# A change to a kernel

A Trainium2 kernel in Tile. Each change is traced through the code before it is run; then its result is given, and at the end why.

## The inputs

From the reference program:

~~~python
D_MODEL = 1024
BATCH = 1
SEQ = 512
DEPTH = 1
CHUNK = 64
Q_BLOCK = 128
PLE_DIM = 256
D_MIX = D_MODEL
D_ATTN = D_MIX // 2
D_CONV = D_MIX - D_ATTN
N_HEADS_A = 4
HEAD_DIM_V = D_ATTN // N_HEADS_A
HEAD_DIM_QK = HEAD_DIM_V // 2
CONV_WIDTH = 3
N_IN_PARTS = 8
D_IN = 4 * D_ATTN + 4 * D_CONV
EPS = 1e-6
SUBLN_EPS = 1e-5
DEPTH_2 = 2
N_MIXERS = 2
FOURIER_GROUPS = 4
FOURIER_GROUP_DIM = D_MODEL // FOURIER_GROUPS
RET_HEADS = 4
RET_QK_DIM = D_MODEL // RET_HEADS
RET_V_DIM = 2 * RET_QK_DIM
RET_CHUNK = 128
ROPE_BASE = 10000.0
D_FF = -(-8 * D_MODEL // (3 * 256)) * 256
_drawn_inputs = setup_inputs
def setup_inputs(seed=0):
    out = dict(first_inputs(seed))
    for name, value in second_inputs(seed + 1).items():
        if name != "x":
            out[name + "_2"] = value
    return out
def setup_inputs(seed=0):
    import zlib
    import numpy as np
    out = dict(_drawn_inputs(seed))
    spreads = {}
    factors = {'lambda_k1': 4.164,
     'lambda_q2': 4.39,
     'subln_gain': 6.354,
     'post_norm_gain': 4.275,
     'ple_norm_gain': 7.597,
     'b_ada_2': 5.312,
     'norm_mix_g_2': 44.333,
     'norm_ffn_g_2': 8.0,
     'final_norm_g_2': 8.049,
     'b_ada_final_2': 4.289}
    for name, (base, spread) in spreads.items():
        noise = np.random.default_rng([zlib.crc32(name.encode()), seed]).standard_normal(out[name].shape)
        drawn = base * np.exp(spread * noise) if base else spread * noise
        out[name] = __import__('jax').numpy.asarray(drawn.astype(out[name].dtype))
    for name, factor in factors.items():
        out[name] = (out[name] * factor).astype(out[name].dtype)
    return out
~~~

## The kernel

This version passes the check below. Parts that the changes do not touch are left out, as marked.

~~~python
import math
import numpy as np
import concourse.bacc as bacc
import concourse.bass as bass
import concourse.tile as tile
from concourse import mybir
from concourse.bass_utils import run_bass_kernel_spmd
F32 = mybir.dt.float32
R = mybir.dt.float32r
BF = mybir.dt.bfloat16
AF = mybir.ActivationFunctionType
ALU = mybir.AluOpType
AXX = mybir.AxisListType.X
D = 1024
T = 512
KD = 8
FT = 22
NEG = -3.0e38
VEC_SIZES = [
    ("pre", 8), ("post", 8), ("pleg", 8), ("subln", 1), ("conv", 12), ("bada", 112),
    ("nmix", 16), ("nffn", 16), ("nfin", 8), ("mask", 1), ("nmask", 1),
]
VEC = {}
# ... lines 24 to 27 left out
NVEC = _o
N_ADA = 112
N_CHUNK = 2 + 32 + 8 + 8 + 3 + 8 + 44 + 22 + 48 + 16 + 44 + 22
FOUR_FIRST = 2 + 32 + 8 + 8 + 3
FOUR = range(FOUR_FIRST, FOUR_FIRST + 8)
class Prog:
    def __init__(self, nc, tc, io, pools):
        self.nc, self.tc, self.io = nc, tc, io
        self.sb, self.tp, self.sp, self.cp, self.pp = pools
        self.n = 0
        self.plan = []
        self.pos = 0
        self.raw = {}
        self.wt = {}
        self.n_dma = 0
        self.n_prep = 0
        self.ahead = 4
        self.cur = -1
        self.hold = False
        self.raw_ahead = 3
        self.ada_dma = 0
        self.ada_done = 0
        self.ada_raw = {}
        self.ada_credit = 0.0
        self.ada_rate = 0.0
        self.ada_limit = N_ADA
    def name(self, s):
        self.n += 1
        return f"{s}{self.n}"
    def big(self, shape=(128, 2, 512), dt=F32, name="b"):
        return self.sb.tile(list(shape), dt, tag="b", name=self.name(name))
    def tmp(self, shape=(128, 512), dt=F32, name="t"):
        return self.tp.tile(list(shape), dt, tag="t", name=self.name(name))
    def small(self, w, name="s"):
        return self.sp.tile([128, w], F32, tag="s", name=self.name(name))
    def const(self, shape, name, dt=F32):
        return self.cp.tile(list(shape), dt, tag=name, name=name)
    def bank(self, name="ps"):
        return self.pp.tile([128, 512], F32, tag="ps", name=self.name(name))
    def dma_to(self, upto):
        nc = self.nc
        while self.n_dma < min(upto, N_CHUNK):
            t = self.big((128, 1024), F32, "raw")
            nc.sync.dma_start(t, self.io["ws"][self.n_dma])
            self.raw[self.n_dma] = t
            self.n_dma += 1
    def prep(self):
        nc = self.nc
        c = self.n_prep
        self.dma_to(c + 1)
        raw = self.raw.pop(c)
        if c in FOUR:
            comb = self.big((128, 4, 2, 128), F32, "comb")
            rv = raw.rearrange("p (g a c) -> p g a c", g=4, a=2)
            nc.vector.scalar_tensor_tensor(
                comb[:, :, 0, :], rv[:, :, 1, :], self.vec("mask", 0), rv[:, :, 0, :], ALU.mult, ALU.add)
            nc.vector.scalar_tensor_tensor(
                comb[:, :, 1, :], rv[:, :, 0, :], self.vec("nmask", 0), rv[:, :, 1, :], ALU.mult, ALU.add)
            raw = comb.rearrange("p g a c -> p (g a c)")
        H = self.big((128, 1024), R, "wh")
        L = self.big((128, 1024), R, "wl")
        nc.scalar.copy(H, raw)
        nc.vector.tensor_tensor(L, raw, H.bitcast(F32), op=ALU.subtract)
        self.wt[c] = (H, L)
        self.n_prep += 1
        self.dma_to(c + 1 + self.raw_ahead)
    def touch(self, c):
        self.cur = c
        while self.n_prep <= c:
            self.prep()
        self.wt.pop(c - 6, None)
        if not self.hold:
            self.tick()
    def tick(self):
        if self.n_prep < min(self.cur + 1 + self.ahead, N_CHUNK):
            self.prep()
        self.ada_credit += self.ada_rate
        while self.ada_credit >= 1.0:
            self.ada_credit -= 1.0
            self.ada_step()
    def block(self, key, width=1):
        c, b = divmod(self.pos, 8)
        assert b + width <= 8
        if b == 0:
            self.touch(c)
        for i in range(width):
            self.plan.append(key + (i,) if width > 1 else key)
        self.pos += width
        H, L = self.wt[c]
        s = slice(b * 128, (b + width) * 128)
        return H[:, s], L[:, s]
    def pad_chunk(self):
        while self.pos % 8:
            self.plan.append(None)
            self.pos += 1
    def ada_load(self, upto):
        while self.ada_dma < min(upto, N_ADA):
            t = self.big((128, 1024), F32, "ada")
            self.nc.sync.dma_start(t, self.io["wada"][self.ada_dma])
            self.ada_raw[self.ada_dma] = t
            self.ada_dma += 1
    def ada_step(self):
        n = self.ada_done
        if n >= self.ada_limit:
            return
        self.ada_load(n + 1)
        junk = self.tmp((128, 1024), BF, "junk")
        self.nc.vector.tensor_tensor_reduce(
            out=junk, in0=self.ada_raw.pop(n), in1=self.cact, scale=1.0, scalar=0.0,
            op0=ALU.mult, op1=ALU.add, accum_out=self.mod[:, n:n + 1])
        self.ada_done += 1
        self.ada_load(min(n + 3, self.ada_limit))
    def ada_need(self, upto):
        while self.ada_done < upto:
            self.ada_step()
    def mod_bias(self, a, b):
        self.ada_need(b)
        self.nc.vector.tensor_tensor(self.mod[:, a:b], self.mod[:, a:b], self.vecs[:, VEC["bada"] + a:VEC["bada"] + b], op=ALU.add)
    def mod_gain(self, name, sc, gain):
        g = self.const((128, 8), name)
        self.nc.vector.scalar_tensor_tensor(g, self.mod[:, sc:sc + 8], 1.0, gain, ALU.add, ALU.mult)
        return g
    def vec(self, name, i):
        o = VEC[name] + i
        return self.vecs[:, o:o + 1]
    def mm3(self, ps, w, r, first, last):
        te = self.nc.tensor
        te.matmul(ps, w[0], r[0], start=first, stop=False)
        te.matmul(ps, w[0], r[1], start=False, stop=False)
        te.matmul(ps, w[1], r[0], start=False, stop=last)
    def split(self, H, L, src, scale=None):
        nc = self.nc
        if scale is None:
            nc.scalar.copy(H, src)
            nc.vector.tensor_tensor(L, src, H.bitcast(F32), op=ALU.subtract)
        else:
            nc.scalar.mul(H, src, scale)
            nc.vector.scalar_tensor_tensor(L, src, scale, H.bitcast(F32), ALU.mult, ALU.subtract)
    def hl(self, t, sl=slice(None)):
        return t[:, 0, sl], t[:, 1, sl]
    def rstd(self, out, parts, dim, eps):
# ... lines 169 to 171 left out
        ps = self.bank("st")
# ... lines 173 to 178 left out
        nc.scalar.activation(out, pv, AF.Sqrt, bias=eps, scale=1.0 / dim)
        nc.vector.reciprocal(out, out)
    def gemm_group(self, name, ms, ks, rhs, nk=None):
        ps = {m: self.bank() for m in ms}
        nk = len(ks)
        for i, k in enumerate(ks):
            for m in ms:
                w = self.block((name, k, m))
                self.mm3(ps[m], w, rhs(k), i == 0, i == nk - 1)
        return ps
    def gemm_tile(self, name, m, ks, rhs):
        ps = self.bank()
        nk = len(ks)
        for i, k in enumerate(ks):
            w = self.block((name, k, m))
            self.mm3(ps, w, rhs(k), i == 0, i == nk - 1)
        return ps
class Norm:
    def __init__(self, p, x, gain, shift, eps, view=None):
        self.p, self.x, self.gain, self.shift, self.eps = p, x, gain, shift, eps
        self.view = view or (lambda ap, hf: ap if hf is None else ap[:, hf * 256:(hf + 1) * 256])
        self.acc = p.tmp(name="acc")
        self.rs = None
        self.cnt = {}
        self.last = {}
    def add(self, k, hf=None):
        p, nc = self.p, self.p.nc
        c = self.cnt.get(hf, 0)
        self.cnt[hf] = c + 1
        src = self.view(self.x(k), hf)
        acc = self.view(self.acc, hf)
        if c == 0:
            nc.scalar.square(acc, src)
            return
        sq = p.tmp(name="sq")
        dst = self.view(sq, hf)
        nc.scalar.square(dst, src)
        if c == KD - 1:
            self.last[hf] = dst
        else:
            nc.vector.tensor_tensor(acc, acc, dst, op=ALU.add)
    def stat(self, hf=None):
        p = self.p
        if self.rs is None:
            self.rs = p.tmp(name="rstd")
        out = self.view(self.rs, hf)
        p.rstd(out, [self.view(self.acc, hf), self.last[hf]], D, self.eps)
    def normed(self, k, hf=None):
        p, nc = self.p, self.p.nc
        t = p.tmp(name="nt")
        tv = self.view(t, hf)
        nc.vector.scalar_tensor_tensor(
            tv, self.view(self.x(k), hf), self.gain[:, k:k + 1], self.view(self.rs, hf), ALU.mult, ALU.mult)
        return tv
    def make(self, h, k, hf=None):
        p, nc = self.p, self.p.nc
        tv = self.normed(k, hf)
        H, L = self.view(h[k][:, 0, :], hf), self.view(h[k][:, 1, :], hf)
        if self.shift is None:
            p.split(H, L, tv)
        else:
            sh = self.shift[:, k:k + 1]
            nc.scalar.activation(H, tv, AF.Identity, bias=sh, scale=1.0)
            nc.vector.scalar_tensor_tensor(L, tv, sh, H.bitcast(F32), ALU.add, ALU.subtract)
def emit(nc, tc, io):
    with (
        tc.tile_pool(name="big", bufs=43) as sb,
        tc.tile_pool(name="tmp", bufs=11) as tp,
        tc.tile_pool(name="small", bufs=16) as sp,
        tc.tile_pool(name="const", bufs=1) as cp,
        tc.tile_pool(name="psum", bufs=8, space=bass.MemoryType.PSUM) as pp,
        tc.manual_schedule(),
    ):
        p = Prog(nc, tc, io, (sb, tp, sp, cp, pp))
        body(p)
        assert p.pos == N_CHUNK * 8, (p.pos, N_CHUNK * 8)
        assert p.ada_done == N_ADA
        return p.plan
def body(p):
    nc, io = p.nc, p.io
    V, S, TE = nc.vector, nc.scalar, nc.tensor
    pT = p.big(name="pT")
    nc.sync.dma_start(pT, io["pT"])
    p.dma_to(1)
    p.vecs = p.const((128, NVEC), "vecs")
    nc.sync.dma_start(p.vecs, io["vecs"])
    xp = []
    for i in range(4):
        t = p.big(name="x")
        nc.sync.dma_start(t, io["xT"][:, 2 * i:2 * i + 2, :])
        xp.append(t)
        if i == 1:
            p.dma_to(2)
    x0 = lambda k: xp[k // 2][:, k % 2, :]
    craw = p.big((128, 1024), F32, "craw")
    nc.sync.dma_start(craw, io["crep"])
    misc = p.const((128, 256 + 256), "misc")
    nc.sync.dma_start(misc, io["misc"])
    ident = misc[:, 0:128]
    p.dma_to(2 + p.raw_ahead)
    p.ones = p.const((128, 128), "ones")
    V.memset(p.ones, 1.0)
    eps6 = p.const((128, 1), "eps6")
    V.memset(eps6, 1e-6)
    eps5 = p.const((128, 1), "eps5")
    V.memset(eps5, 1e-5)
    p.mod = p.const((128, N_ADA), "mod")
    KS = list(range(KD))
    ph = [p.big(dt=R, name="ph") for _ in range(2)]
    p.split(*p.hl(ph[0]), pT[:, 0, :])
    p.prep()
    p.split(*p.hl(ph[1]), pT[:, 1, :])
    p.hold = True
    nrm = Norm(p, x0, p.vecs[:, VEC["pre"]:VEC["pre"] + 8], None, eps6)
    ev = [p.big(name="e") for _ in range(4)]
    e = lambda k: ev[k // 2][:, k % 2, :]
    ple = Norm(p, e, p.vecs[:, VEC["pleg"]:VEC["pleg"] + 8], None, eps6)
    h = [p.big(dt=R, name="h") for _ in range(KD)]
    for m in range(8):
        ps = p.gemm_tile("w_ple_proj", m, [0, 1], lambda k: p.hl(ph[k]))
        V.tensor_copy(e(m), ps)
        ple.add(m)
        if m == 0:
            p.prep()
        nrm.add(m)
    nrm.stat()
    p.prep()
    for k in range(KD):
        nrm.make(h, k)
        if k % 2:
            p.prep()
    ple.stat()
    for k in range(KD):
        V.scalar_tensor_tensor(e(k), e(k), ple.gain[:, k:k + 1], ple.rs, ALU.mult, ALU.mult)
    p.hold = False
    hr = lambda k: p.hl(h[k])
    p.cact = p.const((128, 1024), "cact")
    S.activation(p.cact, craw, AF.Silu)
    p.ada_rate = 0.85
    p.ada_load(2)
    lm = misc[:, 256:512].rearrange("p (a b) -> p a b", a=4)
    lprod = p.tmp((128, 128), name="lp")
    V.tensor_tensor(lprod.rearrange("p (a b) -> p a b", a=2), lm[:, 0:2, :], lm[:, 2:4, :], op=ALU.mult)
    lsum = p.small(2, "ls")
    V.tensor_reduce(lsum, lprod.rearrange("p (a b) -> p a b", a=2), axis=AXX, op=ALU.add)
    lam = p.const((128, 2), "lam")
    S.activation(lsum, lsum, AF.Exp)
    V.memset(lam[:, 0:1], 1.0)
    V.scalar_tensor_tensor(lam[:, 1:2], lsum[:, 1:2], -0.2, lsum[:, 0:1], ALU.add, ALU.subtract)
    sg08 = p.const((128, 1), "sg08")
    V.tensor_scalar_mul(sg08, p.vec("subln", 0), 0.8)
    QK = {}
    def qk_evac(name, hd, ps):
        t = p.big(dt=R, name=name)
        H, L = p.hl(t)
        p.split(H, L, ps, 0.125 if name == "q" else None)
        QK[name, hd] = t
    W_Q, W_K, W_V, W_ZA, W_B, W_C, W_U, W_ZC = (4 * i for i in range(8))
    ps = p.gemm_group("w_in", [W_Q, W_K, W_Q + 1, W_K + 1], KS, hr)
    qk_evac("q", 0, ps[W_Q])
    qk_evac("k", 0, ps[W_K])
    qk_evac("q", 1, ps[W_Q + 1])
    qk_evac("k", 1, ps[W_K + 1])
    strips = [p.big(name="strip") for _ in range(2)]
    for i in range(2):
        nc.sync.dma_start(strips[i], io["strip"][:, 2 * i:2 * i + 2, :])
    def vproj(name, m0, center, between):
        ps = [p.bank("v") for _ in range(4)]
        for k in range(KD):
            w = p.block((name, k, m0), 4)
            for s in range(4):
                p.mm3(ps[s], p.hl(h[k], slice(s * 128, s * 128 + 128)), w, k == 0, k == KD - 1)
            if between:
                between(k)
        out = []
        for s in range(4):
            t = p.big(dt=R, name="v")
            H, L = p.hl(t)
            if center:
                c = p.tmp(name="vc")
                sm = p.small(1, "vs")
                S.activation(c, ps[s], AF.Copy, accum_out=sm)
                S.mul(sm, sm, -1.0 / 512.0)
                S.activation(H, ps[s], AF.Identity, bias=sm, scale=1.0)
# ... lines 363 to 392 left out
        V.tensor_tensor(sm, sm, lam, op=ALU.mult)
# ... lines 394 to 401 left out
        ps = p.bank("tr")
# ... lines 403 to 406 left out
        src = ps[:, 0:128 * lo].rearrange("p (j c) -> p j c", j=lo)
        cs = slice(128 * i, 128 * i + 128)
# ... lines 409 to 416 left out
        ps = p.bank("pv")
# ... lines 418 to 436 left out
    first = merged + [[("c", 0), ("c", 1)]]
    second = [
        [("a", 2, 0), ("a", 2, 1)], [("a", 2, 2), ("b", 2, 0), ("b", 2, 1)], [("a", 2, 3), ("b", 2, 2)],
        [("a", 3, 0), ("a", 3, 1), ("b", 2, 3)], [("a", 3, 2), ("b", 3, 0), ("b", 3, 1), ("c", 2)],
        [("a", 3, 3), ("b", 3, 2)], [("b", 3, 3)], [("c", 3)],
    ]
    def run_units(us):
        for u in us:
            {"a": att_a, "b": att_b, "c": att_c}[u[0]](*u[1:])
# ... lines 446 to 454 left out
        ps = p.gemm_tile("w_in", base + j, KS, hr)
# ... lines 456 to 504 left out
    for hd in range(4):
        t = p.tmp(name="an")
        V.scalar_tensor_tensor(t, at(hd), sg08, held["rs", hd], ALU.mult, ALU.mult)
        V.tensor_tensor(t, t, held["za", hd // 2][:, hd % 2, :], op=ALU.mult)
        mixed[hd] = p.big(dt=R, name="mix")
        p.split(*p.hl(mixed[hd]), t)
    mr = lambda k: p.hl(mixed[k])
    mx = [p.big(name="mx") for _ in range(4)]
    mxv = lambda k: mx[k // 2][:, k % 2, :]
    post = Norm(p, mxv, p.vecs[:, VEC["post"]:VEC["post"] + 8], None, eps6)
    KO = [4, 5, 6, 7, 0, 1, 2, 3]
    ps = p.gemm_group("w_out", [0, 1, 2, 3], KO, mr)
    for m in range(4):
        V.tensor_copy(mxv(m), ps[m])
        for hf in range(2):
            post.add(m, hf)
    xh = [p.big(dt=R, name="xh") for _ in range(KD)]
    def mix_evac(m, hf, ps):
        V.tensor_copy(post.view(mxv(m), hf), ps)
    def make_x(k, hf):
        t = post.normed(k, hf)
        xv = post.view(x(k), hf)
        V.tensor_tensor(xv, xv, t, op=ALU.add)
        p.split(post.view(xh[k][:, 0, :], hf), post.view(xh[k][:, 1, :], hf), xv)
    xr = lambda k: p.hl(xh[k])
    dummy = p.const((128, 1), "dummy")
    def tail(name, ms, ks, rhs, evac, norm, make):
        blocks = {}
        p.hold = True
        def half(m, hf):
            ps = p.bank("tl")
            for i, k in enumerate(ks):
                if hf == 0:
                    blocks[k, m] = p.block((name, k, m))
                r = rhs(k)
                p.mm3(ps[:, :256], blocks[k, m], (norm.view(r[0], hf), norm.view(r[1], hf)), i == 0, i == len(ks) - 1)
            return ps[:, :256]
        n = len(ms)
        for i, m in enumerate(ms):
            evac(m, 0, half(m, 0))
            norm.add(m, 0)
            if i != n - 1:
                p.tick()
        per = [0] + [KD * (i + 1) // (n - 1) - KD * i // (n - 1) for i in range(n - 1)]
        k0 = 0
        for i, m in enumerate(ms):
            ps = half(m, 1)
            if i == 0:
                S.activation(dummy, eps6, AF.Sqrt)
            if i == 1:
                norm.stat(0)
            evac(m, 1, ps)
            norm.add(m, 1)
            for k in range(k0, k0 + per[i]):
                make(k, 0)
            k0 += per[i]
        p.hold = False
    def head(name, ms, h, norm, make):
        ps = {m: p.bank("hd") for m in ms}
        blocks = {}
        p.hold = True
        for k in range(KD):
            for m in ms:
                blocks[k, m] = p.block((name, k, m))
                p.mm3(ps[m][:, 0:256], blocks[k, m], p.hl(h[k], slice(0, 256)), k == 0, k == KD - 1)
            if k == 1:
                norm.stat(1)
            if k >= 3:
                make(k - 3, 1)
        for k in range(KD - 3, KD):
            make(k, 1)
        for k in range(KD):
            for m in ms:
                p.mm3(ps[m][:, 256:512], blocks[k, m], p.hl(h[k], slice(256, 512)), k == 0, k == KD - 1)
            if k % 2:
                p.tick()
        p.hold = False
        return ps
    tail("w_out", [4, 5, 6, 7], KO, mr, mix_evac, post, make_x)
    def gate_evac(m, hf, ps, view):
        t = p.tmp(name="gt")
        tv = view(t, hf)
        S.activation(tv, ps, AF.Sigmoid)
        V.tensor_tensor(tv, tv, view(e(m), hf), op=ALU.mult)
        xv = view(x(m), hf)
        V.tensor_tensor(xv, xv, tv, op=ALU.add)
    p.mod_bias(0, 16)
    G = p.mod_gain("G0", 8, p.vecs[:, VEC["nmix"]:VEC["nmix"] + 8])
    def inter(ap, hf):
        if hf is None:
            return ap
        return ap.rearrange("p (a b c) -> p b a c", a=2, b=2)[:, hf]
    n0 = Norm(p, x, G, p.mod[:, 0:8], eps6, view=inter)
    ps = head("w_ple_gate", [0, 1, 2, 3], xh, post, make_x)
    for m in range(4):
        gate_evac(m, None, ps[m], lambda ap, hf: ap)
        for hf in range(2):
            n0.add(m, hf)
    hpm = [p.big((128, 2, 2, 256), R, "hpm") for _ in range(KD)]
    def make_pm(k, hf):
        t = n0.normed(k, hf)
        sh = n0.shift[:, k:k + 1]
        t2 = p.tmp((128, 2, 2, 128), F32, "t2")
        S.activation(t2[:, 0], t, AF.Identity, bias=sh, scale=1.0)
        cs = slice(128 * hf, 128 * hf + 128)
        V.tensor_tensor(t2[:, 1, 0], t2[:, 0, 0], t2[:, 0, 1], op=ALU.add)
        V.tensor_tensor(t2[:, 1, 1], t2[:, 0, 0], t2[:, 0, 1], op=ALU.subtract)
        p.split(hpm[k][:, 0, :, cs], hpm[k][:, 1, :, cs], t2[:, 1])
    def gate_tail(m, hf, ps):
        gate_evac(m, hf, ps.rearrange("p (a c) -> p a c", a=2), inter)
    tail("w_ple_gate", [4, 5, 6, 7], KS, xr, gate_tail, n0, make_pm)
    tf = [p.block(("dft", j, 0), 2) for j in range(2)]
    UH = {}
    UL = {}
    def stage1(s):
        for pm in range(2):
            UH[pm, s] = p.big((128, 2, 4, 128), R, "UH")
            UL[pm, s] = p.big((128, 2, 4, 128), R, "UL")
        for gq in range(2):
            for pm in range(2):
                ps = p.bank("f1")
                for gi in range(2):
                    g = gq * 2 + gi
                    for j in range(2):
                        t = hpm[2 * g + j]
                        w = (t[:, 0, pm, 128 * s:128 * s + 128], t[:, 1, pm, 128 * s:128 * s + 128])
                        p.mm3(ps[:, 256 * gi:256 * gi + 256], w, tf[j], j == 0, j == 1)
                src = ps.rearrange("p (g a c) -> p a g c", g=2, a=2)
                p.split(UH[pm, s][:, :, 2 * gq:2 * gq + 2, :], UL[pm, s][:, :, 2 * gq:2 * gq + 2, :], src)
    stage1(0)
    n0.stat(1)
    for k in range(KD):
        make_pm(k, 1)
        if k in (3, 7):
            p.tick()
    stage1(1)
    tt = {}
    for eo in range(2):
        for cs in range(2):
            for s in range(2):
                tt[eo, cs, s] = p.block(("dftt", 4 * eo + 2 * cs + s, 0), 2)
    p.pad_chunk()
    f = [p.big(dt=R, name="f") for _ in range(8)]
    fps = p.bank("f128")
    for eo in range(2):
        for s in range(2):
            w = tuple(u[eo, s].rearrange("p a g c -> p (a g c)")[:, 512:1024].rearrange("p (m q) -> p m q", q=4)[:, :, 0]
                      for u in (UH, UL))
            p.mm3(fps[:, 256 * eo:256 * eo + 256], w, tt[eo, 0, s], s == 0, s == 1)
    f128 = p.tmp(name="f128")
    for g in range(4):
        for ab in range(2):
            ps = p.bank("f2")
            for eo in range(2):
                for s in range(2):
                    w = (UH[eo, s][:, ab, g, :], UL[eo, s][:, ab, g, :])
                    p.mm3(ps[:, 256 * eo:256 * eo + 256], w, tt[eo, ab, s], s == 0, s == 1)
            t = f[2 * g + ab]
            ov = lambda i, t=t: t[:, i, :].rearrange("p (t e) -> p e t", e=2)
            p.split(ov(0), ov(1), ps.rearrange("p (e t) -> p e t", e=2))
            if ab == 1:
                src = fps[32 * g:32 * g + 1].rearrange("p (e t) -> p e t", e=2)
                p.split(ov(0)[0:1], ov(1)[0:1], src)
            else:
                p.tick()
    fr = lambda k: p.hl(f[k])
    p.mod_bias(16, 48)
    def res_evac(gcol):
        def ev_(m, hf, ps):
            xv = x(m) if hf is None else x(m)[:, hf * 256:(hf + 1) * 256]
            V.scalar_tensor_tensor(xv, ps, p.mod[:, gcol + m:gcol + m + 1], xv, ALU.mult, ALU.add)
        return ev_
    class Four:
        pass
    def four_group(ms):
        ps = {m: p.bank() for m in ms}
        bl = {}
        for m in ms:
            for k in range(KD):
                bl[k, m] = p.block(("four", k, m))
        for k in range(KD):
            for m in ms:
                p.mm3(ps[m], bl[k, m], fr(k), k == 0, k == KD - 1)
        return ps
    nf = []
    G1 = p.mod_gain("G1", 32, p.vecs[:, VEC["nffn"]:VEC["nffn"] + 8])
    n1 = Norm(p, x, G1, p.mod[:, 24:32], eps6)
    ev1 = res_evac(16)
    for ms in ((0, 1), (2, 3)):
        ps = four_group(ms)
        for m in ms:
            ev1(m, None, ps[m])
            for hf in range(2):
                n1.add(m, hf)
    def layer_tail(name, ms, ks, rhs, ev_, norm):
        hh = [p.big(dt=R, name="h") for _ in range(KD)]
        make = lambda k, hf: norm.make(hh, k, hf)
        tail(name, ms, ks, rhs, ev_, norm, make)
        return hh, make
    def ffn(layer, h, norm, make, gcol, next_norm):
        name_in, name_out = f"ffn_in{layer}", f"ffn_out{layer}"
        hrr = lambda k: p.hl(h[k])
        hid = {}
        def pair_evac(m, pg, pu):
            t = p.tmp(name="sg")
            S.activation(t, pg, AF.Silu)
            V.tensor_tensor(t, pu, t, op=ALU.mult)
            hid[m] = p.big(dt=R, name="hid")
            p.split(*p.hl(hid[m]), t)
        ps = head(name_in, [0, FT, 1, FT + 1], h, norm, make)
        pair_evac(0, ps[0], ps[FT])
        pair_evac(1, ps[1], ps[FT + 1])
        ev_ = res_evac(gcol)
        hdr = lambda k: p.hl(hid[k])
        nh = FT // 2
        for half in range(2):
            for m in range(half * nh, half * nh + nh):
                if m in hid:
                    continue
                pg = p.gemm_tile(name_in, m, KS, hrr)
                pu = p.gemm_tile(name_in, FT + m, KS, hrr)
                pair_evac(m, pg, pu)
            ks = list(range(half * nh, half * nh + nh))
            if half == 1:
                nn = next_norm()
            ps = p.gemm_group(name_out, [0, 1, 2, 3], ks, hdr)
            for m in range(4):
                ev_(m, None, ps[m])
                if half == 1:
                    for hf in range(2):
                        nn.add(m, hf)
            if half == 0:
                for m in range(4, 8):
                    ev_(m, None, p.gemm_tile(name_out, m, ks, hdr))
            else:
                return nn, ks, hdr, ev_, name_out
    hh, make = layer_tail("four", [4, 5, 6, 7], KS, fr, ev1, n1)
    def norm2():
        p.mod_bias(48, 64)
        G2 = p.mod_gain("G2", 56, p.vecs[:, VEC["nmix"] + 8:VEC["nmix"] + 16])
        return Norm(p, x, G2, p.mod[:, 48:56], eps6)
    n2, ks, hdr, ev_, nm = ffn(0, hh, n1, make, 40, norm2)
    hh, make2 = layer_tail(nm, [4, 5, 6, 7], ks, hdr, ev_, n2)
# ... lines 748 to 757 left out
    for hd in range(4):
# ... lines 759 to 785 left out
        def scores(j):
            ps = p.bank("rs")
            for d in range(2):
                p.mm3(ps, p.hl(kk[d], slice(128 * j, 128 * j + 128)), p.hl(q[d]), d == 0, d == 1)
            t = p.tmp(name="sd")
            V.tensor_tensor(t, ps, strip[:, 384 - 128 * j:896 - 128 * j], op=ALU.mult)
            o = p.big(dt=R, name="sd")
            p.split(*p.hl(o), t)
            sd.append(o)
        def between(k):
            if k in (4, 5, 6, 7):
                scores(k - 4)
        vv = vproj("ret_in", 16 + 4 * hd, True, between)
        sgt = [p.big(name="sgt") for _ in range(2)]
        def gtile(d):
            ps = p.gemm_tile("ret_in", 32 + 4 * hd + d, KS, hrr)
            S.activation(sgt[d // 2][:, d % 2, :], ps, AF.Silu)
# ... lines 803 to 821 left out
        rs = p.tmp(name="rrs")
# ... lines 823 to 834 left out
        if hd % 2 == 1:
            ks = list(range(4 * hd - 4, 4 * hd + 4))
            orr = lambda k: p.hl(outs[k])
            ps = p.gemm_group("ret_out", [0, 1, 2, 3], ks, orr)
            for m in range(4):
                evr(m, None, ps[m])
                if hd == 3:
                    for hf in range(2):
                        n3.add(m, hf)
            if hd == 1:
                for m in range(4, 8):
                    evr(m, None, p.gemm_tile("ret_out", m, ks, orr))
                for k in ks:
                    outs.pop(k)
    hh, make3 = layer_tail("ret_out", [4, 5, 6, 7], ks, orr, evr, n3)
    def norm4():
        p.mod_bias(96, 112)
        G4 = p.mod_gain("G4", 104, p.vecs[:, VEC["nfin"]:VEC["nfin"] + 8])
        return Norm(p, x, G4, p.mod[:, 96:104], eps6)
    n4, ks, hdr, ev_, nm = ffn(1, hh, n3, make3, 88, norm4)
    ot = {}
    def make_out(k, hf):
        t = n4.normed(k, hf)
        if k % 2 == 0:
            ot[hf] = p.tmp((128, 2, 256), F32, "o")
        S.activation(ot[hf][:, k % 2, :], t, AF.Identity, bias=n4.shift[:, k:k + 1], scale=1.0)
        if k % 2 == 1:
            nc.sync.dma_start(io["out"][:, k - 1:k + 1, 256 * hf:256 * hf + 256], ot[hf])
    tail(nm, [4, 5, 6, 7], ks, hdr, ev_, n4, make_out)
    n4.stat(1)
    for k in range(KD):
        make_out(k, 1)
def const_tables():
    f64 = np.float64
    pidx = np.arange(128)[:, None]
    c = np.arange(512)[None, :]
    strip = np.empty((128, 4, 512), np.float32)
    slopes = np.exp2(-8.0 * np.arange(1, 5, dtype=np.float32) / 4).astype(np.float32)
    for hd in range(4):
        dist = np.abs(pidx + 384 - c).astype(np.float32)
        s = -slopes[hd] * dist
        blocked = (c >= 384) & ((c - 384) // 64 > pidx // 64)
        strip[:, hd, :] = np.where(blocked, np.float32(-1e30), s)
    half = 128
    inv = (10000.0 ** (-np.arange(half, dtype=f64) / half))
    ang = inv[:, None] * np.arange(T, dtype=f64)[None, :]
    rope = np.stack([np.cos(ang), np.sin(ang)], axis=1).astype(np.float32)
    lg = np.log1p(-np.exp2(-5.0 - np.arange(4, dtype=f64)))
    ret = np.empty((4, 128, 896), np.float32)
    diff = np.arange(896)[None, :] - 384 - pidx
    for hd in range(4):
        fw = np.exp(lg[hd] * np.abs(diff))
        bw = np.exp(lg[3 - hd] * np.abs(diff))
        ret[hd] = (np.where(diff >= 0, fw, bw) / 16.0).astype(np.float32)
    j = np.arange(256, dtype=f64)[:, None]
    kk = np.arange(129, dtype=f64)[None, :]
    ph = 2.0 * np.pi * ((j * kk) % 256) / 256.0
    dft = np.concatenate([np.cos(ph[:, :128]), np.cos(ph[:, 128:129]), np.sin(ph[:, 1:128])], axis=1).astype(np.float32)
    s = np.arange(256, dtype=f64)[:, None]
    tt = np.arange(256, dtype=f64)[None, :]
    tabs = []
    for eo in range(2):
        ph = 2.0 * np.pi * ((s * (2 * tt + eo)) % 512) / 512.0
        for fn in (np.cos, np.sin):
            tabs.append(fn(ph) / math.sqrt(512.0 * 256.0))
    dftt = np.concatenate(tabs, axis=0).astype(np.float32)
    return strip, rope, ret, dft, dftt
def pack(plan, mats):
    ws = np.zeros((N_CHUNK, 128, 1024), np.float32)
    for i, key in enumerate(plan):
# ... lines 905 to 907 left out
        name, k, m = key[:3]
        if len(key) > 3:
            m = m + key[3]
        if name == "four":
            g, ab = divmod(k, 2)
            rows = g * 256 + (np.arange(128) if ab == 0 else np.concatenate([[128], np.arange(255, 128, -1)]))
            ws[c, :, b * 128:(b + 1) * 128] = mats["four"][rows, m * 128:(m + 1) * 128]
        else:
            ws[c, :, b * 128:(b + 1) * 128] = mats[name][k * 128:(k + 1) * 128, m * 128:(m + 1) * 128]
    return ws
def cols(a):
    return np.ascontiguousarray(np.asarray(a, np.float32).reshape(-1, 128).T)
def kernel(x, p, pre_norm_gain, w_in, lambda_q1, lambda_k1, lambda_q2, lambda_k2, subln_gain, conv_w,
           w_out, post_norm_gain, w_ple_proj, ple_norm_gain, w_ple_gate, c_2, w_ada_2, b_ada_2,
           norm_mix_g_2, norm_ffn_g_2, w_fourier_out_2, w_ret_in_2, w_ret_out_2, w_ffn_in_2,
           w_ffn_out_2, final_norm_g_2, w_ada_final_2, b_ada_final_2):
    nc = bacc.Bacc("TRN2", target_bir_lowering=False, num_devices=1)
    shapes = {
        "xT": (128, 8, 512), "pT": (128, 2, 512), "vecs": (128, NVEC), "misc": (128, 512),
        "crep": (128, 1024), "wada": (N_ADA, 128, 1024), "ws": (N_CHUNK, 128, 1024),
        "strip": (128, 4, 512), "rope": (128, 2, 512), "ret": (4, 128, 896),
    }
    io = {n: nc.dram_tensor(n, s, F32, kind="ExternalInput").ap() for n, s in shapes.items()}
    io["out"] = nc.dram_tensor("out", (128, 8, 512), F32, kind="ExternalOutput").ap()
    with tile.TileContext(nc) as tc:
        plan = emit(nc, tc, io)
    a = lambda v: np.asarray(v)
    strip, rope, ret, dft, dftt = const_tables()
    ffn_in, ffn_out = a(w_ffn_in_2), a(w_ffn_out_2)
# ... lines 937 to 940 left out
    }
    mask = np.ones((128, 1), np.float32)
    mask[0] = 0.0
    vec_parts = [
        cols(pre_norm_gain), cols(post_norm_gain), cols(ple_norm_gain), cols(subln_gain), cols(conv_w),
        np.concatenate([cols(b_ada_2), cols(b_ada_final_2)], axis=1),
        cols(norm_mix_g_2), cols(norm_ffn_g_2), cols(final_norm_g_2), mask, -mask,
    ]
    lamv = np.concatenate([a(v).reshape(1, 64) for v in (lambda_q1, lambda_q2, lambda_k1, lambda_k2)], axis=1)
    misc = np.concatenate([np.eye(128, dtype=np.float32), np.zeros((128, 128), np.float32),
                           np.broadcast_to(lamv, (128, 256))], axis=1)
    wada = np.concatenate([a(w_ada_2)[0], a(w_ada_2)[1], a(w_ada_final_2)], axis=1)
    arrays = {
        "xT": np.ascontiguousarray(a(x)[0].T.reshape(8, 128, 512).transpose(1, 0, 2)),
        "pT": np.ascontiguousarray(a(p)[0, 0].T.reshape(2, 128, 512).transpose(1, 0, 2)),
        "vecs": np.ascontiguousarray(np.concatenate(vec_parts, axis=1)),
        "misc": np.ascontiguousarray(misc),
        "crep": np.ascontiguousarray(np.broadcast_to(a(c_2), (128, 1024))),
        "wada": np.ascontiguousarray(wada.T).reshape(N_ADA, 128, 1024),
        "ws": pack(plan, mats),
        "strip": strip, "rope": rope, "ret": ret,
    }
    r = run_bass_kernel_spmd(nc, [arrays], core_ids=[0])
    out = np.asarray(r.results[0]["out"])
    return np.ascontiguousarray(out.transpose(1, 0, 2).reshape(1024, 512).T).reshape(1, 512, 1024)
~~~

## The check

Each version is built for the chip and then run in the instruction-level simulator with its race detector on. The run must end, and the outputs must be finite and agree with the reference within bounds. A version can fail by a data race, a semaphore race, a deadlock, NaN or inf, wrong values, a read of memory that it has not written, or a refusal by the build. The simulator fills memory that was never written with NaN and refuses most reads of bytes that still belong to an earlier tile. Tile gives a tile its slot at its first write; tiles of one tag take their slots in the order in which the code first writes them, while other ready work may be reordered; a deadlock over slots is found when the kernel is built.

## Change 1, to the kernel above

~~~diff
--- before.py
+++ after.py
@@ -41,7 +41,7 @@
         self.wt = {}
         self.n_dma = 0
         self.n_prep = 0
-        self.ahead = 4
+        self.ahead = 5
         self.cur = -1
         self.hold = False
         self.raw_ahead = 3
@@ -98,9 +98,13 @@
         self.wt.pop(c - 6, None)
         if not self.hold:
             self.tick()
-    def tick(self):
+    def tick(self, ada=True):
         if self.n_prep < min(self.cur + 1 + self.ahead, N_CHUNK):
             self.prep()
+            if ada and self.n_prep < min(self.cur + self.ahead - 1, N_CHUNK):
+                self.prep()
+        if not ada:
+            return
         self.ada_credit += self.ada_rate
         while self.ada_credit >= 1.0:
             self.ada_credit -= 1.0
@@ -230,16 +234,33 @@
         nc.vector.scalar_tensor_tensor(
             tv, self.view(self.x(k), hf), self.gain[:, k:k + 1], self.view(self.rs, hf), ALU.mult, ALU.mult)
         return tv
-    def make(self, h, k, hf=None):
+    def stages(self, h, hf=None):
         p, nc = self.p, self.p.nc
-        tv = self.normed(k, hf)
-        H, L = self.view(h[k][:, 0, :], hf), self.view(h[k][:, 1, :], hf)
-        if self.shift is None:
-            p.split(H, L, tv)
-        else:
-            sh = self.shift[:, k:k + 1]
-            nc.scalar.activation(H, tv, AF.Identity, bias=sh, scale=1.0)
-            nc.vector.scalar_tensor_tensor(L, tv, sh, H.bitcast(F32), ALU.add, ALU.subtract)
+        got = {}
+        def first(k):
+            got[k] = self.normed(k, hf)
+        def second(k):
+            tv = got.pop(k)
+            H, L = self.view(h[k][:, 0, :], hf), self.view(h[k][:, 1, :], hf)
+            if self.shift is None:
+                p.split(H, L, tv)
+            else:
+                sh = self.shift[:, k:k + 1]
+                nc.scalar.activation(H, tv, AF.Identity, bias=sh, scale=1.0)
+                nc.vector.scalar_tensor_tensor(L, tv, sh, H.bitcast(F32), ALU.add, ALU.subtract)
+        return [first, second]
+class Pipe:
+    def __init__(self, stages, n=KD):
+        self.stages, self.n, self.i = stages, n, 0
+    def step(self, count=1):
+        for _ in range(count):
+            for s, fn in enumerate(self.stages):
+                if 0 <= self.i - s < self.n:
+                    fn(self.i - s)
+            self.i += 1
+    def finish(self):
+        while self.i < self.n + len(self.stages) - 1:
+            self.step()
 def emit(nc, tc, io):
     with (
         tc.tile_pool(name="big", bufs=43) as sb,
@@ -258,8 +279,22 @@
     nc, io = p.nc, p.io
     V, S, TE = nc.vector, nc.scalar, nc.tensor
     pT = p.big(name="pT")
-    nc.sync.dma_start(pT, io["pT"])
-    p.dma_to(1)
+    nc.sync.dma_start(pT[:, 0, :], io["pT"][:, 0, :])
+    c0 = p.big((128, 1024), F32, "raw")
+    nc.sync.dma_start(c0[:, 0:512], io["ws"][0, :, 0:512])
+    nc.sync.dma_start(pT[:, 1, :], io["pT"][:, 1, :])
+    nc.sync.dma_start(c0[:, 512:1024], io["ws"][0, :, 512:1024])
+    p.n_dma = 1
+    xn = []
+    for i in range(4):
+        t = p.big((128, 1024), F32, "xn")
+        nc.sync.dma_start(t, io["xN"][:, i, :])
+        xn.append(t)
+        if i == 2:
+            p.dma_to(2)
+    misc = p.const((128, 256 + 256), "misc")
+    nc.sync.dma_start(misc, io["misc"])
+    ident = misc[:, 0:128]
     p.vecs = p.const((128, NVEC), "vecs")
     nc.sync.dma_start(p.vecs, io["vecs"])
     xp = []
@@ -267,15 +302,10 @@
         t = p.big(name="x")
         nc.sync.dma_start(t, io["xT"][:, 2 * i:2 * i + 2, :])
         xp.append(t)
-        if i == 1:
-            p.dma_to(2)
+        p.dma_to(3 + i)
     x0 = lambda k: xp[k // 2][:, k % 2, :]
     craw = p.big((128, 1024), F32, "craw")
     nc.sync.dma_start(craw, io["crep"])
-    misc = p.const((128, 256 + 256), "misc")
-    nc.sync.dma_start(misc, io["misc"])
-    ident = misc[:, 0:128]
-    p.dma_to(2 + p.raw_ahead)
     p.ones = p.const((128, 128), "ones")
     V.memset(p.ones, 1.0)
     eps6 = p.const((128, 1), "eps6")
@@ -285,37 +315,60 @@
     p.mod = p.const((128, N_ADA), "mod")
     KS = list(range(KD))
     ph = [p.big(dt=R, name="ph") for _ in range(2)]
-    p.split(*p.hl(ph[0]), pT[:, 0, :])
-    p.prep()
-    p.split(*p.hl(ph[1]), pT[:, 1, :])
+    W0 = (p.big((128, 1024), R, "wh"), p.big((128, 1024), R, "wl"))
+    for i in range(2):
+        p.split(*p.hl(ph[i]), pT[:, i, :])
+        cs = slice(512 * i, 512 * i + 512)
+        p.split(W0[0][:, cs], W0[1][:, cs], c0[:, cs])
+    p.wt[0] = W0
+    p.n_prep = 1
     p.hold = True
     nrm = Norm(p, x0, p.vecs[:, VEC["pre"]:VEC["pre"] + 8], None, eps6)
     ev = [p.big(name="e") for _ in range(4)]
     e = lambda k: ev[k // 2][:, k % 2, :]
     ple = Norm(p, e, p.vecs[:, VEC["pleg"]:VEC["pleg"] + 8], None, eps6)
     h = [p.big(dt=R, name="h") for _ in range(KD)]
+    hp = Pipe(nrm.stages(h))
+    ssq = p.small(4, "ssq")
+    diag = p.tmp(name="diag")
     for m in range(8):
         ps = p.gemm_tile("w_ple_proj", m, [0, 1], lambda k: p.hl(ph[k]))
-        V.tensor_copy(e(m), ps)
-        ple.add(m)
+        S.copy(e(m), ps)
         if m == 0:
             p.prep()
-        nrm.add(m)
-    nrm.stat()
+        if m in (1, 2, 3, 4):
+            junk = p.tmp((128, 1024), BF, "junk")
+            S.activation(junk, xn[m - 1], AF.Square, accum_out=ssq[:, m - 1:m])
+        if m == 4:
+            S.activation(ssq, ssq, AF.Sqrt, bias=eps6, scale=1.0 / D)
+            V.reciprocal(ssq, ssq)
+            for j in range(4):
+                V.tensor_scalar_mul(diag[:, 128 * j:128 * j + 128], ident, ssq[:, j:j + 1])
+            p.prep()
+        if m == 6:
+            nrm.rs = p.bank("rsb")
+            TE.matmul(nrm.rs, p.ones, diag, start=True, stop=True)
+    hp.step(3)
     p.prep()
-    for k in range(KD):
-        nrm.make(h, k)
-        if k % 2:
-            p.prep()
-    ple.stat()
-    for k in range(KD):
-        V.scalar_tensor_tensor(e(k), e(k), ple.gain[:, k:k + 1], ple.rs, ALU.mult, ALU.mult)
+    hp.step(2)
+    for m in range(4):
+        ple.add(m)
+    hp.step(2)
+    p.prep()
+    hp.finish()
+    for m in range(4, 8):
+        ple.add(m)
+    p.prep()
     p.hold = False
     hr = lambda k: p.hl(h[k])
     p.cact = p.const((128, 1024), "cact")
-    S.activation(p.cact, craw, AF.Silu)
-    p.ada_rate = 0.85
-    p.ada_load(2)
+    def after_head():
+        ple.stat()
+        S.activation(p.cact, craw, AF.Silu)
+        p.ada_load(2)
+        p.ada_rate = 0.9
+        for k in range(KD):
+            V.scalar_tensor_tensor(e(k), e(k), ple.gain[:, k:k + 1], ple.rs, ALU.mult, ALU.mult)
     lm = misc[:, 256:512].rearrange("p (a b) -> p a b", a=4)
     lprod = p.tmp((128, 128), name="lp")
     V.tensor_tensor(lprod.rearrange("p (a b) -> p a b", a=2), lm[:, 0:2, :], lm[:, 2:4, :], op=ALU.mult)
@@ -339,6 +392,7 @@
     qk_evac("k", 0, ps[W_K])
     qk_evac("q", 1, ps[W_Q + 1])
     qk_evac("k", 1, ps[W_K + 1])
+    after_head()
     strips = [p.big(name="strip") for _ in range(2)]
     for i in range(2):
         nc.sync.dma_start(strips[i], io["strip"][:, 2 * i:2 * i + 2, :])
@@ -521,11 +575,14 @@
     xh = [p.big(dt=R, name="xh") for _ in range(KD)]
     def mix_evac(m, hf, ps):
         V.tensor_copy(post.view(mxv(m), hf), ps)
-    def make_x(k, hf):
-        t = post.normed(k, hf)
-        xv = post.view(x(k), hf)
-        V.tensor_tensor(xv, xv, t, op=ALU.add)
-        p.split(post.view(xh[k][:, 0, :], hf), post.view(xh[k][:, 1, :], hf), xv)
+    def make_x(hf):
+        def first(k):
+            t = post.normed(k, hf)
+            xv = post.view(x(k), hf)
+            V.tensor_tensor(xv, xv, t, op=ALU.add)
+        def second(k):
+            p.split(post.view(xh[k][:, 0, :], hf), post.view(xh[k][:, 1, :], hf), post.view(x(k), hf))
+        return [first, second]
     xr = lambda k: p.hl(xh[k])
     dummy = p.const((128, 1), "dummy")
     def tail(name, ms, ks, rhs, evac, norm, make):
@@ -543,41 +600,39 @@
         for i, m in enumerate(ms):
             evac(m, 0, half(m, 0))
             norm.add(m, 0)
-            if i != n - 1:
-                p.tick()
-        per = [0] + [KD * (i + 1) // (n - 1) - KD * i // (n - 1) for i in range(n - 1)]
-        k0 = 0
+            if i < 2:
+                p.tick(False)
+        pipe = Pipe(make(0))
         for i, m in enumerate(ms):
             ps = half(m, 1)
             if i == 0:
                 S.activation(dummy, eps6, AF.Sqrt)
-            if i == 1:
                 norm.stat(0)
             evac(m, 1, ps)
             norm.add(m, 1)
-            for k in range(k0, k0 + per[i]):
-                make(k, 0)
-            k0 += per[i]
+            if i > 0:
+                pipe.step(3)
+        pipe.finish()
         p.hold = False
     def head(name, ms, h, norm, make):
         ps = {m: p.bank("hd") for m in ms}
         blocks = {}
         p.hold = True
+        pipe = Pipe(make(1))
         for k in range(KD):
             for m in ms:
                 blocks[k, m] = p.block((name, k, m))
                 p.mm3(ps[m][:, 0:256], blocks[k, m], p.hl(h[k], slice(0, 256)), k == 0, k == KD - 1)
-            if k == 1:
+            if k == 2:
                 norm.stat(1)
-            if k >= 3:
-                make(k - 3, 1)
-        for k in range(KD - 3, KD):
-            make(k, 1)
+        pipe.step(4)
         for k in range(KD):
             for m in ms:
                 p.mm3(ps[m][:, 256:512], blocks[k, m], p.hl(h[k], slice(256, 512)), k == 0, k == KD - 1)
+            pipe.step(2)
             if k % 2:
-                p.tick()
+                p.tick(False)
+        pipe.finish()
         p.hold = False
         return ps
     tail("w_out", [4, 5, 6, 7], KO, mr, mix_evac, post, make_x)
@@ -601,72 +656,91 @@
         for hf in range(2):
             n0.add(m, hf)
     hpm = [p.big((128, 2, 2, 256), R, "hpm") for _ in range(KD)]
-    def make_pm(k, hf):
-        t = n0.normed(k, hf)
-        sh = n0.shift[:, k:k + 1]
-        t2 = p.tmp((128, 2, 2, 128), F32, "t2")
-        S.activation(t2[:, 0], t, AF.Identity, bias=sh, scale=1.0)
+    def make_pm(hf):
         cs = slice(128 * hf, 128 * hf + 128)
-        V.tensor_tensor(t2[:, 1, 0], t2[:, 0, 0], t2[:, 0, 1], op=ALU.add)
-        V.tensor_tensor(t2[:, 1, 1], t2[:, 0, 0], t2[:, 0, 1], op=ALU.subtract)
-        p.split(hpm[k][:, 0, :, cs], hpm[k][:, 1, :, cs], t2[:, 1])
+        got = {}
+        def first(k):
+            t = n0.normed(k, hf)
+            t2 = p.tmp((128, 2, 2, 128), F32, "t2")
+            S.activation(t2[:, 0], t, AF.Identity, bias=n0.shift[:, k:k + 1], scale=1.0)
+            got[k] = t2
+        def second(k):
+            t2 = got[k]
+            V.tensor_tensor(t2[:, 1, 0], t2[:, 0, 0], t2[:, 0, 1], op=ALU.add)
+            V.tensor_tensor(t2[:, 1, 1], t2[:, 0, 0], t2[:, 0, 1], op=ALU.subtract)
+            S.copy(hpm[k][:, 0, :, cs], t2[:, 1])
+        def third(k):
+            t2 = got.pop(k)
+            V.tensor_tensor(hpm[k][:, 1, :, cs], t2[:, 1], hpm[k][:, 0, :, cs].bitcast(F32), op=ALU.subtract)
+        return [first, second, third]
     def gate_tail(m, hf, ps):
         gate_evac(m, hf, ps.rearrange("p (a c) -> p a c", a=2), inter)
     tail("w_ple_gate", [4, 5, 6, 7], KS, xr, gate_tail, n0, make_pm)
     tf = [p.block(("dft", j, 0), 2) for j in range(2)]
     UH = {}
     UL = {}
-    def stage1(s):
+    def stage1(s, gq):
+        if gq == 0:
+            for pm in range(2):
+                UH[pm, s] = p.big((128, 2, 4, 128), R, "UH")
+                UL[pm, s] = p.big((128, 2, 4, 128), R, "UL")
         for pm in range(2):
-            UH[pm, s] = p.big((128, 2, 4, 128), R, "UH")
-            UL[pm, s] = p.big((128, 2, 4, 128), R, "UL")
-        for gq in range(2):
-            for pm in range(2):
-                ps = p.bank("f1")
-                for gi in range(2):
-                    g = gq * 2 + gi
-                    for j in range(2):
-                        t = hpm[2 * g + j]
-                        w = (t[:, 0, pm, 128 * s:128 * s + 128], t[:, 1, pm, 128 * s:128 * s + 128])
-                        p.mm3(ps[:, 256 * gi:256 * gi + 256], w, tf[j], j == 0, j == 1)
-                src = ps.rearrange("p (g a c) -> p a g c", g=2, a=2)
-                p.split(UH[pm, s][:, :, 2 * gq:2 * gq + 2, :], UL[pm, s][:, :, 2 * gq:2 * gq + 2, :], src)
-    stage1(0)
+            ps = p.bank("f1")
+            for gi in range(2):
+                g = gq * 2 + gi
+                for j in range(2):
+                    t = hpm[2 * g + j]
+                    w = (t[:, 0, pm, 128 * s:128 * s + 128], t[:, 1, pm, 128 * s:128 * s + 128])
+                    p.mm3(ps[:, 256 * gi:256 * gi + 256], w, tf[j], j == 0, j == 1)
+            src = ps.rearrange("p (g a c) -> p a g c", g=2, a=2)
+            p.split(UH[pm, s][:, :, 2 * gq:2 * gq + 2, :], UL[pm, s][:, :, 2 * gq:2 * gq + 2, :], src)
+    stage1(0, 0)
     n0.stat(1)
-    for k in range(KD):
-        make_pm(k, 1)
-        if k in (3, 7):
-            p.tick()
-    stage1(1)
+    stage1(0, 1)
+    pipe = Pipe(make_pm(1))
+    pipe.step(3)
     tt = {}
     for eo in range(2):
         for cs in range(2):
             for s in range(2):
                 tt[eo, cs, s] = p.block(("dftt", 4 * eo + 2 * cs + s, 0), 2)
     p.pad_chunk()
+    fps = {}
+    def stage2(g, ab, s):
+        if s == 0:
+            fps[g, ab] = p.bank("f2")
+        for eo in range(2):
+            w = (UH[eo, s][:, ab, g, :], UL[eo, s][:, ab, g, :])
+            p.mm3(fps[g, ab][:, 256 * eo:256 * eo + 256], w, tt[eo, ab, s], s == 0 and eo == 0, s == 1)
     f = [p.big(dt=R, name="f") for _ in range(8)]
-    fps = p.bank("f128")
+    def stage2_evac(g, ab):
+        t = f[2 * g + ab]
+        ov = lambda i: t[:, i, :].rearrange("p (t e) -> p e t", e=2)
+        p.split(ov(0), ov(1), fps.pop((g, ab)).rearrange("p (e t) -> p e t", e=2))
+        if ab == 1:
+            src = fps["n"][32 * g:32 * g + 1].rearrange("p (e t) -> p e t", e=2)
+            p.split(ov(0)[0:1], ov(1)[0:1], src)
+    for g in range(2):
+        for ab in range(2):
+            stage2(g, ab, 0)
+    pipe.step(2)
+    stage1(1, 0)
+    pipe.finish()
+    stage1(1, 1)
+    fps["n"] = p.bank("f128")
     for eo in range(2):
         for s in range(2):
             w = tuple(u[eo, s].rearrange("p a g c -> p (a g c)")[:, 512:1024].rearrange("p (m q) -> p m q", q=4)[:, :, 0]
                       for u in (UH, UL))
-            p.mm3(fps[:, 256 * eo:256 * eo + 256], w, tt[eo, 0, s], s == 0, s == 1)
-    f128 = p.tmp(name="f128")
+            p.mm3(fps["n"][:, 256 * eo:256 * eo + 256], w, tt[eo, 0, s], s == 0 and eo == 0, s == 1)
     for g in range(4):
         for ab in range(2):
-            ps = p.bank("f2")
-            for eo in range(2):
-                for s in range(2):
-                    w = (UH[eo, s][:, ab, g, :], UL[eo, s][:, ab, g, :])
-                    p.mm3(ps[:, 256 * eo:256 * eo + 256], w, tt[eo, ab, s], s == 0, s == 1)
-            t = f[2 * g + ab]
-            ov = lambda i, t=t: t[:, i, :].rearrange("p (t e) -> p e t", e=2)
-            p.split(ov(0), ov(1), ps.rearrange("p (e t) -> p e t", e=2))
-            if ab == 1:
-                src = fps[32 * g:32 * g + 1].rearrange("p (e t) -> p e t", e=2)
-                p.split(ov(0)[0:1], ov(1)[0:1], src)
-            else:
-                p.tick()
+            if g >= 2:
+                stage2(g, ab, 0)
+            stage2(g, ab, 1)
+            stage2_evac(g, ab)
+            if ab == 0:
+                p.tick(False)
     fr = lambda k: p.hl(f[k])
     p.mod_bias(16, 48)
     def res_evac(gcol):
@@ -698,7 +772,7 @@
                 n1.add(m, hf)
     def layer_tail(name, ms, ks, rhs, ev_, norm):
         hh = [p.big(dt=R, name="h") for _ in range(KD)]
-        make = lambda k, hf: norm.make(hh, k, hf)
+        make = lambda hf: norm.stages(hh, hf)
         tail(name, ms, ks, rhs, ev_, norm, make)
         return hh, make
     def ffn(layer, h, norm, make, gcol, next_norm):
@@ -853,17 +927,20 @@
         return Norm(p, x, G4, p.mod[:, 96:104], eps6)
     n4, ks, hdr, ev_, nm = ffn(1, hh, n3, make3, 88, norm4)
     ot = {}
-    def make_out(k, hf):
-        t = n4.normed(k, hf)
-        if k % 2 == 0:
-            ot[hf] = p.tmp((128, 2, 256), F32, "o")
-        S.activation(ot[hf][:, k % 2, :], t, AF.Identity, bias=n4.shift[:, k:k + 1], scale=1.0)
-        if k % 2 == 1:
-            nc.sync.dma_start(io["out"][:, k - 1:k + 1, 256 * hf:256 * hf + 256], ot[hf])
+    def make_out(hf):
+        got = {}
+        def first(k):
+            got[k] = n4.normed(k, hf)
+        def second(k):
+            if k % 2 == 0:
+                ot[hf] = p.tmp((128, 2, 256), F32, "o")
+            S.activation(ot[hf][:, k % 2, :], got.pop(k), AF.Identity, bias=n4.shift[:, k:k + 1], scale=1.0)
+            if k % 2 == 1:
+                nc.sync.dma_start(io["out"][:, k - 1:k + 1, 256 * hf:256 * hf + 256], ot[hf])
+        return [first, second]
     tail(nm, [4, 5, 6, 7], ks, hdr, ev_, n4, make_out)
     n4.stat(1)
-    for k in range(KD):
-        make_out(k, 1)
+    Pipe(make_out(1)).finish()
 def const_tables():
     f64 = np.float64
     pidx = np.arange(128)[:, None]
@@ -923,7 +1000,7 @@
            w_ffn_out_2, final_norm_g_2, w_ada_final_2, b_ada_final_2):
     nc = bacc.Bacc("TRN2", target_bir_lowering=False, num_devices=1)
     shapes = {
-        "xT": (128, 8, 512), "pT": (128, 2, 512), "vecs": (128, NVEC), "misc": (128, 512),
+        "xT": (128, 8, 512), "xN": (128, 4, 1024), "pT": (128, 2, 512), "vecs": (128, NVEC), "misc": (128, 512),
         "crep": (128, 1024), "wada": (N_ADA, 128, 1024), "ws": (N_CHUNK, 128, 1024),
         "strip": (128, 4, 512), "rope": (128, 2, 512), "ret": (4, 128, 896),
     }
@@ -952,6 +1029,7 @@
     wada = np.concatenate([a(w_ada_2)[0], a(w_ada_2)[1], a(w_ada_final_2)], axis=1)
     arrays = {
         "xT": np.ascontiguousarray(a(x)[0].T.reshape(8, 128, 512).transpose(1, 0, 2)),
+        "xN": np.ascontiguousarray(a(x)[0].reshape(4, 128, 1024).transpose(1, 0, 2)),
         "pT": np.ascontiguousarray(a(p)[0, 0].T.reshape(2, 128, 512).transpose(1, 0, 2)),
         "vecs": np.ascontiguousarray(np.concatenate(vec_parts, axis=1)),
         "misc": np.ascontiguousarray(misc),
~~~

### Trace

1. Diff in order, no judgement.
- `ahead` 4 to 5; `tick(ada)` may prep twice: tag `b`, 43 slots of 4 KiB.
- `Norm.make` becomes `stages`; a new `Pipe` runs stage s on index `i - s`.
- Start: split DMAs of `pT` and chunk 0 (`c0`, `W0`), four `xn` tiles, `misc` moved up, the raw DMAs reordered.
- First norm: `ssq`, `diag`, and `nrm.rs` in a PSUM bank; `ple` work moves into `after_head`.
- `make_x`, `tail`, `head`: pipes; `stat` moves.
- Fourier: `make_pm` in three stages, `stage1(s, gq)`, `stage2` split by s with four held banks, `f128` later.
- `make_out` staged; `xN` added on the host.

2. Start. Does chunk 0 still enter as the plan expects? `c0` takes `ws[0]` in two halves, `W0` is split from both, then `p.wt[0] = W0` and `p.n_prep = 1`, with `p.n_dma = 1` set earlier. `dma_to(2)` then starts with chunk 1, so `raw[1]` exists for the prep at m = 0. Chunk 1 is touched at m = 4, when `n_prep` is 2. The key `raw[0]` is never popped. Consistent.

3. First norm. `xN` puts token 128j+p in `xn[j]` partition p, so `ssq[:, j]` is that token's sum of squares. The four columns are written at m = 1 to 4, before the Sqrt at m = 4. `diag` is the identity times `ssq[:, j]`, and `p.ones` as the stationary operand gives every output partition the rstd of each column's token. The output is 512 fp32, one bank. `normed` then has one PSUM tensor input, which the Trainium skill's PSUM page permits for VectorE (at most one). `nrm.acc` is no longer written, so by the slot rule it takes no slot. `ident`, `ones` and `eps6` are written earlier. Values agree.

4. `after_head`. Does an `ada_step` read `cact` before the Silu? `ada_rate` starts at 0.0 and is set to 0.9 inside `after_head`, after the Silu; no credit accrues during the first `gemm_group`. `e` is scaled there, long before `gate_evac` reads it. Closed.

5. `head` with its pipe. The first pass reads columns 0:256, finished by `pipe.finish()` in `tail`. `pipe.step(4)` runs i = 0..3, so `second` has finished 0..2 before the second pass. At k = 0 `h[0]` is ready; each trip adds two steps, so before k = 3 ten steps have run and `second` has covered all eight. The last trip, k = 7, is ready. `norm.stat(1)` at k = 2 precedes the first step. Two-stage pipes hold here.

6. `tail`. `stat(0)` at i = 0 follows all eight hf-0 adds, four by the caller and four in the first loop. Steps begin at i = 1, after the stat. `finish` completes the pipe. Slots at `w_out`, i = 2 of the second loop: mixed 8, mx 4, x 4, e 4, xh 5, live weight chunks 8, raw 3, ada 2 = 38 of 43. The first loop reaches about 39. These counts leave room.

7. Fourier, `stage1(0, ...)`. It reads hpm token columns 0:128, all written by `tail`'s `make_pm(0)` pipe, which finishes. `n0.stat(1)` comes between and needs only the hf-1 adds. Fine.

8. Fourier, `make_pm(1)`. Is every hpm part that `stage1(1, 0)` reads written by then? The H half comes from `second` (`S.copy(hpm[k][:, 0, :, cs], ...)`), the L half only from `third` (`hpm[k][:, 1, :, cs]`). Running the pipe:
- `pipe.step(3)`: i=0 first(0); i=1 first(1), second(0); i=2 first(2), second(1), third(0).
- `pipe.step(2)`: i=3 first(3), second(2), third(1); i=4 first(4), second(3), third(2).

After five steps L is written for k = 0, 1, 2; H for k = 0..3. No other step of this pipe lies between.

`stage1(1, 0)` runs gq = 0, gi = 0, 1, so g = 0, 1 and `t = hpm[2 * g + j]` is hpm[0], [1], [2], [3]. With s = 1 it takes `t[:, 1, pm, 128:256]` as the L weight. For hpm[3] that region is written by third(3) alone, at i = 5, which is in `pipe.finish()` on the line after `stage1(1, 0)`. `make_pm(0)` wrote only columns 0:128 of that L half.

9. Can reordering rescue this? Dependencies follow the code's order: a read traced before the only write gives a write-after-read edge, so third(3) comes after the matmuls. At the read, hpm[3] already owns its slot through its earlier writes, but these bytes were not written by this tile. They hold an earlier `b` tile's data or, in a fresh slot, NaN fill. `mm3` reads `w[1]` in its third matmul, so the read takes place, first at pm = 0, g = 1, j = 1.

10. Remaining places. `stage2` opens two column groups in a bank, with start only at `s == 0 and eo == 0`. The Trainium skill's PSUM page says that `first_mm` clears the bank's bits and that a matmul without it overwrites where the bit is clear; thus by these bits alone eo = 1, s = 0 overwrites columns 256:512, and s = 1 accumulates. The bits of the `f128` bank go the same way. Four held f2 banks, two f1 at a time and f128 fit eight. `stage1(1, 1)` reads hpm[4..7] after `finish`, so it is complete. `make_out(1)` fully drains its pipe, and its `ot` tile is written before its DMA.

11. Left out: `rstd`, the attention bodies and part of the retention section; they do not bear on step 8.

12. Weighing: the one fault found is certain on every schedule. The L half of hpm[3], token half 1, is read one pipe step before its only write. The simulator refuses this matmul's read of bytes that belong to an earlier tile or were never written, and this is met before any output is compared. Slot pressure in unseen attention code remains only a possibility. The forecast is failure by a read of unwritten tile data.

Verdict before the run: it reads memory that it has not written, or goes out of bounds (chance of passing: 3 in 100).

### Result

The version read memory that it had not written, or went out of bounds.

~~~text
RuntimeError: Attempt to read data for sbuf tensor hpm568_2885 (id: 468) accessed memory that's potentially conflicting with
  - wh529_2626 (line 58, 
~~~

## Why change 1 failed

Another version passed the same check. Against the failing version:

~~~diff
--- before.py
+++ after.py
@@ -711,7 +711,7 @@
             fps[g, ab] = p.bank("f2")
         for eo in range(2):
             w = (UH[eo, s][:, ab, g, :], UL[eo, s][:, ab, g, :])
-            p.mm3(fps[g, ab][:, 256 * eo:256 * eo + 256], w, tt[eo, ab, s], s == 0 and eo == 0, s == 1)
+            p.mm3(fps[g, ab][:, 256 * eo:256 * eo + 256], w, tt[eo, ab, s], s == 0 and eo == 0, s == 1 and eo == 1)
     f = [p.big(dt=R, name="f") for _ in range(8)]
     def stage2_evac(g, ab):
         t = f[2 * g + ab]
@@ -723,7 +723,7 @@
     for g in range(2):
         for ab in range(2):
             stage2(g, ab, 0)
-    pipe.step(2)
+    pipe.step(3)
     stage1(1, 0)
     pipe.finish()
     stage1(1, 1)
@@ -732,7 +732,7 @@
         for s in range(2):
             w = tuple(u[eo, s].rearrange("p a g c -> p (a g c)")[:, 512:1024].rearrange("p (m q) -> p m q", q=4)[:, :, 0]
                       for u in (UH, UL))
-            p.mm3(fps["n"][:, 256 * eo:256 * eo + 256], w, tt[eo, 0, s], s == 0 and eo == 0, s == 1)
+            p.mm3(fps["n"][:, 256 * eo:256 * eo + 256], w, tt[eo, 0, s], s == 0 and eo == 0, s == 1 and eo == 1)
     for g in range(4):
         for ab in range(2):
             if g >= 2:
~~~

The skewed pipe leaves one write too late. `third(k)` alone writes the low half `hpm[k][:, 1, :, cs]`, two pipe steps after `first(k)`. `pipe.step(3)` and `pipe.step(2)` run i = 0 to 4, so `third` has covered k = 0, 1, 2 and `second` k = 0 to 3. Then `stage1(1, 0)` takes `hpm[2 * g + j]` for g = 0, 1, which is hpm[0] to hpm[3]. The third matmul of `mm3` reads `w[1]` of hpm[3] in columns 128:256, written only at i = 5 inside the later `pipe.finish()`. The slot came from an earlier tile, and the message names a `wh` tile under an `hpm` tile; that this is hpm[3] is likely, since no index is printed.

The deciding rule comes from the check: the simulator refuses most reads of bytes still belonging to an earlier tile, this matmul's read among them.

Changing `pipe.step(2)` to `pipe.step(3)` runs third(3) before the read, a real cure. The two `stop` edits do not bear on it. The earlier kernel was protected by finishing `make_pm(k, 1)` for every k before `stage1(1)`.

A chip would be harmed: the code puts the read before the only write, so old weight bytes would enter the product (not run).

The trace in hindsight. The forecast was right. Step 8 decided it by running five pipe steps: low halves for k = 0, 1, 2 against a need for 0 to 3; step 9 closed it with the only writer coming later. Step 5's ten pipe steps before k = 3 and step 10's seven banks also hold. Step 6's slot totals rest partly on an assumed prefetch depth and on left-out attention code, and it proved nothing about space. The result confirms that the build got past slot allocation. It does not test step 10's accumulation flags at s = 1 in `f2` or any of those in `f128`; the passing version keeps the same `start` condition and narrows `stop`.

To carry over. When a producer loop becomes a skewed pipe whose steps are interleaved with a consumer, count for each consumer call which index the last stage, not the first, has reached, separately for every half or column range that the consumer reads.
